# A change to a kernel

A Trainium2 kernel in raw Bass. Each change is traced through the code before it is run; then its result is given, and at the end why.

## The inputs

From the reference program:

~~~python
D_MODEL = 1024
BATCH = 1
SEQ = 1024
DEPTH = 2
POOL_WIDTH = 512
POOL_WINDOWS = (2, 4, 8, 16)
POOL_GROUP = POOL_WIDTH // len(POOL_WINDOWS)
CONV_WIDTH = 512
CONV_K = 3
AB_IN = 2 * POOL_WIDTH + 4 * CONV_WIDTH
AB_MIX = POOL_WIDTH + CONV_WIDTH
MLA_HEADS = 16
QK_NOPE = 64
QK_ROPE = 32
V_HEAD = 64
Q_LORA = 768
KV_LORA = 256
QK_HEAD = QK_NOPE + QK_ROPE
MLA_WIDTH = MLA_HEADS * V_HEAD
C_IN = Q_LORA + KV_LORA + QK_ROPE + MLA_WIDTH
ROPE_THETA = 10000.0
Q_BLOCK = 128
EPS = 1e-6
N_EVEN = (DEPTH + 1) // 2
N_ODD = DEPTH // 2
kernel_name = "hybrid_pool_shortconv_mla_trunk"
_drawn_inputs = setup_inputs
def setup_inputs(seed: int = 0) -> dict:
    key = jax.random.key(seed)
    ks = jax.random.split(key, 17)
    nrm = jax.random.normal
    f32 = jnp.float32
    x = nrm(ks[0], (BATCH, SEQ, D_MODEL), f32)
    offset = jax.random.randint(ks[1], (BATCH, 1), 0, 1024, dtype=jnp.int32)
    positions = (offset + jnp.arange(SEQ, dtype=jnp.int32)[None, :]).astype(jnp.int32)
    return {
        "x": x,
        "positions": positions,
        "norm_ab": 1.0 + 0.02 * nrm(ks[2], (N_EVEN, D_MODEL), f32),
        "w_in_ab": nrm(ks[3], (N_EVEN, D_MODEL, AB_IN), f32) * D_MODEL ** -0.5,
        "pool_w": nrm(ks[4], (N_EVEN, len(POOL_WINDOWS), POOL_GROUP, POOL_GROUP), f32) * POOL_GROUP ** -0.5,
        "pool_scale": 1.0 + 0.1 * nrm(ks[5], (N_EVEN, POOL_WIDTH), f32),
        "conv_w": nrm(ks[6], (N_EVEN, CONV_K, CONV_WIDTH), f32) * CONV_K ** -0.5,
        "w_out_ab": nrm(ks[7], (N_EVEN, AB_MIX, D_MODEL), f32) * AB_MIX ** -0.5,
        "norm_c": 1.0 + 0.02 * nrm(ks[8], (N_ODD, D_MODEL), f32),
        "w_in_c": nrm(ks[9], (N_ODD, D_MODEL, C_IN), f32) * D_MODEL ** -0.5,
        "q_lat_norm": 1.0 + 0.02 * nrm(ks[10], (N_ODD, Q_LORA), f32),
        "w_uq": nrm(ks[11], (N_ODD, Q_LORA, MLA_HEADS * QK_HEAD), f32) * Q_LORA ** -0.5,
        "kv_lat_norm": 1.0 + 0.02 * nrm(ks[12], (N_ODD, KV_LORA), f32),
        "w_ukv": nrm(ks[13], (N_ODD, KV_LORA, MLA_HEADS * (QK_NOPE + V_HEAD)), f32) * KV_LORA ** -0.5,
        "q_head_norm": 1.0 + 0.02 * nrm(ks[14], (N_ODD, QK_HEAD), f32),
        "k_head_norm": 1.0 + 0.02 * nrm(ks[15], (N_ODD, QK_HEAD), f32),
        "w_out_c": nrm(ks[16], (N_ODD, MLA_WIDTH, D_MODEL), f32) * MLA_WIDTH ** -0.5,
    }
def setup_inputs(seed=0):
    import zlib
    import numpy as np
    out = dict(_drawn_inputs(seed))
    spreads = {}
    factors = {'norm_ab': 3.122,
     'norm_c': 8.0,
     'q_lat_norm': 8.0,
     'kv_lat_norm': 8.0,
     'q_head_norm': 8.0,
     'k_head_norm': 8.0}
    for name, (base, spread) in spreads.items():
        noise = np.random.default_rng([zlib.crc32(name.encode()), seed]).standard_normal(out[name].shape)
        drawn = base * np.exp(spread * noise) if base else spread * noise
        out[name] = __import__('jax').numpy.asarray(drawn.astype(out[name].dtype))
    for name, factor in factors.items():
        out[name] = (out[name] * factor).astype(out[name].dtype)
    return out
~~~

## The kernel

This version passes the check below. Parts that the changes do not touch are left out, as marked.

~~~python
from contextlib import ExitStack
import concourse.bass as bass
import numpy as np
from concourse import mybir
F32 = mybir.dt.float32
F32R = mybir.dt.float32r
I32 = mybir.dt.int32
F16 = mybir.dt.float16
BF16 = mybir.dt.bfloat16
ACT = mybir.ActivationFunctionType
ALU = mybir.AluOpType
AX_X, AX_XY = mybir.AxisListType.X, mybir.AxisListType.XY
P = 128
# ... lines 14 to 17 left out
NK = D // P
# ... lines 19 to 23 left out
HEADS, NOPE, ROPE, VH = 16, 64, 32, 64
# ... lines 25 to 29 left out
KV_COLS = HEADS * (NOPE + VH)
Z_COL = Q_LORA + KV_LORA + ROPE
C_IN = Z_COL + HEADS * VH
# ... lines 33 to 41 left out
HPG = 4
VGROUPS = HEADS // HPG
V_TOP = 2.0 ** 14
KVG, QG = HPG * (NOPE + VH), HPG * QKH
GROUP_W = KKV * KVG + KQ * QG
PLAIN_GATES = 4
LATER_PAIRS = (KQ + KKV + NK - PLAIN_GATES) // 2
# ... lines 49 to 96 left out
class Joint:
    def __init__(self, nc, ctx, ring_at, w_place, lat_lo):
        def sem(name):
            return ctx.enter_context(nc.semaphore(f"joint_{name}"))
        def at(name, shape, dt, offset):
            return nc.alloc_sbuf_tensor_at(f"joint_{name}", shape, dt, offset=offset)
# ... lines 103 to 108 left out
        self.rstd_at = w_place + GROUP_W * 4 + (KQ + KKV) * S * 4
# ... lines 110 to 115 left out
        kv_hi = at("kv_hi0", [P, KKV, KVG], F32R, ring_at + tile)
        places = (ring_at + 2 * tile, ring_at + 5 * tile, self.rstd_at + S * 4)
        pairs = [at(f"uq_hi0_{n}", [P, 2, QG], F32R, place) for n, place in enumerate(places)]
# ... lines 119 to 125 left out
def front(nc, x_t, gamma, w_in, pool_w, pool_scale, conv_w, w_out, x1_t, gamma1, w_lat, positions, q_lat_g, kv_lat_g,
          q_head_g, k_head_g, w_ukv, w_uq, ident, arena, ring_at, w_place, banks, joint, y, latent, gate, rms_qkv, q_tab,
# ... lines 128 to 135 left out
    ROPE0 = Z0 + PLAIN_GATES
    TILES = ROPE0 + 1
    GATE_PAIRS = PAIRED + LAT // 2
    def at(name, shape, dt, offset):
        return nc.alloc_sbuf_tensor_at(f"front_{name}", shape, dt, offset=offset)
    def both(name, offset):
        return at(name, [P, RING, NK, P], F32, offset), at(f"{name}_lo", [P, RING, NK, P], F32R, offset)
    w, w_lo = both("w", ring_at)
    w_hi = at("w_hi", [P, RING, NK, P], F32R, ring_at + RING * NK * P * 4)
    ROW = S * 4
# ... lines 146 to 157 left out
    a_four_hi, a_four_lo = [at(f"a4_{n}", [P, 4, BANK], F16, ring_at + (n * RING + 1) * NK * P * 4) for n in (1, 0)]
    a_three_hi, a_three_lo = [at(f"a3_{n}", [P, 3, BANK], F16, ring_at + (n * RING + 2) * NK * P * 4) for n in (1, 0)]
# ... lines 160 to 171 left out
    u, za, hb, bb, cb, zb = [row(name, n) for n, name in enumerate(("u", "za", "hb", "bb", "cb", "zb"))]
    sums = at("sums", [P, 2, S], F32, w_place + 6 * ROW)
    d_hi, d_lo, rstd_all = row("d_hi", 8, F32R), row("d_lo", 9, F32R), at("rstd_all", [P, S], F32, joint.rstd_at)
# ... lines 175 to 180 left out
    spare = joint.rstd_at + ROW
    ring_row = [ring_at + n * ROW for n in range(2 * RING)]
    xg_at = {0: w_place + 7 * ROW, 4: w_place + 8 * ROW, 1: w_place + 9 * ROW, 5: w_place + 10 * ROW,
             2: w_place + 5 * ROW, 6: spare, 3: spare + ROW, 7: spare + 2 * ROW}
# ... lines 185 to 192 left out
    held = [at(f"held{n}", [P, S], F32, w_place + place * ROW) for n, place in enumerate((3, 4, 1, 5))]
# ... lines 194 to 197 left out
    set_even = at("set_even", [P, FORMS, 2, BANK], F16, spare)
    odd_at = [place + half * (ROW // 2) for place in (arena, arena + ROW, ring_row[0], ring_row[3]) for half in range(2)]
    set_odd = [at(f"set_odd{i}", [P, 2, BANK], F16, odd_at[i]) for i in range(FORMS)]
    later_snap = [at(f"later_snap{n}", [P, BANK], F32, place) for n, place in enumerate(
# ... lines 202 to 211 left out
    assert pw_at + 10 * TAB <= joint.rstd_at
# ... lines 213 to 219 left out
    warm = sb("warm", [P, NT])
# ... lines 221 to 241 left out
    gate_scaled = sem("gate_scaled")
    turned_in, last_scaled = sem("turned_in"), sem("last_scaled")
# ... lines 244 to 250 left out
    silued, d_ready, pool_ready, mixed = sem("silued"), sem("d_ready"), sem("pool_ready"), sem("mixed")
# ... lines 252 to 260 left out
    w_raw_in, lat_high, w_high, roped = sem("w_raw_in"), sem("lat_high"), sem("w_high"), joint.roped
    lat_hi, lat_lo = joint.lat_hi, joint.lat_lo
    EARLY_SPLIT = (1, 2, 3, 4, 0, KQ, KQ + 1, KQ - 1)
    SIX = 6
    STAGED0, RIGHT0 = 4 * CHUNKS, 6 * CHUNKS
    joint.row_in, joint.ones, joint.silued = x_in, ones, silued
    joint.form_high, joint.form_low, joint.snapped, joint.s_added = form_high, form_low, snapped, s_added
    joint.row_peak, joint.row_spread, joint.scale_set = row_peak, row_spread, scale_set
    RIGHT_PART = {0: 1, 3: 2, 5: 2, 1: 3, 2: 4, 4: 5, 6: 6}
    peaked, small_turned, topped, top_spread = sem("peaked"), sem("small_turned"), sem("topped"), sem("top_spread")
    dest = [u, za, hb, bb, cb, zb]
    Y_ORDER = [r * GROUPS + g for g in range(GROUPS) for r in range(2)]
    SPLIT_ORDER = [0, 1, 2, 4, 5, 6, 3, 7]
    Z_PART, PAIR_PARTS = (1, 5), ((0, 2), (3, 4))
    FIRST_FORMS = 3 * CHUNKS
    s_first = [sums[:, n // 2, n % 2 * BANK:(n % 2 + 1) * BANK] for n in range(4)]
    halves = [slice(0, BANK), slice(BANK, S)]
    STEPS = (slice(0, 1), slice(1, 2), slice(2, 3), slice(3, NK))
    first_k, later_k = STEPS[0], slice(1, NK)
    joint.act_high, joint.act_low, joint.act_done = act_high, act_low, RIGHT0 + SIX * CHUNKS
    joint.t_added, joint.t_done = t_added, STAGED0 + 4 * CHUNKS
# ... lines 282 to 287 stand in the diff
    def ring_bank(n):
        return n % RING if n < OUT0 else (n + 1) % RING
    def ring_use(n):
        return 1 if n < RING else 2 if n < OUT0 else 3 + (n - OUT0) // RING
    def weight(n, which):
        if RING <= n < RING + EARLY:
            return (early_w, early_hi, early_lo)[which][n - RING][:]
        return (w, w_hi, w_lo)[which][:, ring_slot(n)]
    def weight_rows(n):
        if n < OUT0:
            source, col = w_in, Z_PART[n // GROUPS] * MIX + n % GROUPS * P
        elif n < Z0:
            source, col = w_out, (n - OUT0) * P
        else:
            source, col = w_lat, LAT * P if n == ROPE0 else Z_COL + (n - Z0) * P
        return source.rearrange("(k p) c -> p k c", p=P)[:, :, col:col + P]
    def place_free(eng, n):
        if RING + EARLY <= n < OUT0:
            eng.wait_ge(proj_ready, ring_slot(n) + 1)
        elif n == OUT0:
            eng.wait_ge(proj_ready, OUT0)
# ... lines 309 to 312 left out
    def pair_columns(p, m):
# ... lines 314 to 317 left out
        return w_lat, Z_COL + (PLAIN_GATES + 2 * (p - GATE_PAIRS) + m) * P
# ... lines 319 to 358 left out
    def pair_dest(p, m):
# ... lines 360 to 363 left out
        return gate[:, PLAIN_GATES + 2 * (p - GATE_PAIRS) + m, :]
# ... lines 365 to 379 left out
    def sync(sp):
# ... lines 381 to 392 left out
        def load_pair(p):
# ... lines 394 to 402 left out
            elif p == PAIRED + 2:
                sp.wait_ge(act_low, RIGHT0 + SIX * CHUNKS)
                sp.wait_ge(silued, OUT0 + PLAIN_GATES - 1)
# ... lines 406 to 464 left out
        sp.wait_ge(silued, OUT0 + PLAIN_GATES)
# ... lines 466 to 474 left out
    def gpsimd(pool):
# ... lines 476 to 484 left out
        def left_sums(p):
# ... lines 486 to 493 left out
            if p == PAIRED + 1:
                pool.wait_ge(silued, OUT0 + 1)
# ... lines 496 to 520 left out
    def scalar(act):
# ... lines 522 to 524 left out
        nc.scalar.activation(warm[:], ones[:, :NT], ACT.Copy)
# ... lines 526 to 538 left out
        def x_split(k, cols=slice(0, S)):
            act.wait_ge(x_in[k], 16)
            nc.scalar.activation(act0_hi[:, k, cols], x[:, k, cols], ACT.Copy, scale=gam[:, k:k + 1]).then_inc(x_high, 1)
# ... lines 542 to 563 left out
        def pair_forms(p, which):
# ... lines 565 to 573 left out
            for i in which:
# ... lines 575 to 578 left out
                nc.scalar.activation(form_split(p, i, 0), form(p, i), ACT.Copy,
                                     scale=w_scale[:, p % 2:p % 2 + 1]).then_inc(form_high, 1)
        def snapshot(p, i):
# ... lines 582 to 584 left out
            nc.scalar.activation(snap_of(p, i), pair_bank(p, i), ACT.Copy, scale=unscale[:, p % 2:p % 2 + 1]).then_inc(snapped, 1)
        def last_quarter(p):
# ... lines 587 to 593 left out
            nc.scalar.activation(pair_dest(p, 1)[:, halves[0]], pair_bank(p, 6), ACT.Copy,
                                 scale=unscale[:, p % 2:p % 2 + 1]).then_inc(c21_done, 1)
# ... lines 596 to 600 left out
        def first_tap(g):
            act.wait_ge(ch_ready, g + 1)
            nc.scalar.activation(sums[:, 1], sums[:, 0], ACT.Copy, scale=cw[:, CONV_K - 1, g:g + 1]).then_inc(tapped, 1)
# ... lines 604 to 633 left out
        def paired():
# ... lines 635 to 637 left out
            for p in range(PAIRED):
# ... lines 639 to 650 left out
                if p == 1:
                    act.wait_ge(evacuated, OUT0)
                    nc.scalar.activation(y[:, OUT0 - 1, :], y[:, OUT0 - 1, :], ACT.Silu).then_inc(silued, 1)
                    high(OUT0)
                if p + 1 < PAIRED:
                    pair_forms(p + 1, range(FORMS))
                else:
                    for n in (1, 2):
                        high(OUT0 + n)
                    for i in range(3):
                        y_split(i)
                if p + 1 == PAIRED:
                    for i in range(3, 6):
                        y_split(i)
                last_quarter(p)
            y_split(6)
            first_tap(GROUPS - 1)
            y_split(7)
        def rights(c):
            act.wait_ge(later_scaled, 1)
            for part in range(SIX):
                if part >= 2:
                    act.wait_ge(t_added, STAGED0 + 4 * c + part - 1)
                nc.scalar.activation(right_split(c, part, 0), right_source(c, part), ACT.Copy,
                                     scale=later_scale[:, 0:1]).then_inc(act_high, 1)
# ... lines 676 to 683 stand in the diff
                act.wait_ge(c21_done, p + 1)
                if m in (0, KQ):
                    sq_dst = sq[:, 0 if m == 0 else 1, :]
                else:
                    sq_dst = squares[:]
                    earlier = m - 1 if m < KQ else m - 2
                    if earlier:
                        act.wait_ge(lat_summed, earlier)
                nc.scalar.activation(sq_dst, latent[:, m, :], ACT.Square).then_inc(lat_squared, 1)
        def latent_high(m):
            if m in (KQ - 1, KQ, KQ + 1):
                act.wait_ge(roped, 1)
            elif m == 0:
                act.wait_ge(form_low, FORMS * ALL_PAIRS)
            else:
                act.wait_ge(wide_read, 1)
            nc.scalar.activation(lat_hi[:, m, :], latent[:, m, :], ACT.Copy, scale=gam_lat[:, m:m + 1]).then_inc(lat_high, 1)
        def first_weights():
            act.wait_ge(w_raw_in, 16 * (KKV + KQ))
            for k in range(KKV):
                nc.scalar.activation(joint.kv_hi0[k], joint.kv_raw0[k], ACT.Copy).then_inc(w_high, 1)
            for k in range(KQ):
                nc.scalar.activation(joint.uq_hi0[k], joint.uq_raw0[k], ACT.Copy).then_inc(w_high, 1)
        def later_paired():
            for p in range(PAIRED, ALL_PAIRS):
# ... lines 709 to 713 left out
                if p == PAIRED:
                    plain_silu(PLAIN_GATES - 1)
# ... lines 716 to 719 left out
                if last_pair:
                    latent_high(0)
                snapshot(p, 1)
                if p == GATE_PAIRS - 1:
                    latent_high(2)
                if p == GATE_PAIRS:
                    latent_high(4)
                if last_pair:
                    for m in (KQ, KQ + 1):
                        latent_high(m)
                if late_square:
                    latent_squares(p - 1, [1])
                snapshot(p, 2)
                if p == PAIRED + 1:
                    act.wait_ge(reduced, 2)
                    nc.scalar.activation(trig[:], red[:], ACT.Sin).then_inc(trig_done, 1)
                if last_pair:
                    latent_high(KQ - 1)
                if not last_pair:
                    pair_forms(p + 1, range(FORMS))
# ... lines 740 to 751 stand in the diff
                continue
            if 2 <= n and not OUT0 - 2 <= n <= OUT0:
                high(n + 2)
            if n < OUT0:
                act.wait_ge(evacuated, n + 1)
                nc.scalar.activation(y[:, n, :], y[:, n, :], ACT.Silu).then_inc(silued, 1)
                if RING - 1 <= n < RING - 1 + CHUNKS:
                    first_forms(n - RING + 1)
                if n == OUT0 - 2:
                    pair_forms(0, range(FORMS))
            else:
                m = n - OUT0
                act.wait_ge(evacuated, n + 1)
                nc.scalar.activation(act1_hi[:, m, :], x1[m % RING][:], ACT.Copy,
                                     scale=gam1[:, m:m + 1]).then_inc(x1_high, 1)
                nc.scalar.activation(xg[m][:], x1[m % RING][:], ACT.Copy,
                                     scale=gam1[:, m:m + 1]).then_inc(xg_ready, 1)
                if m >= 2:
                    act.wait_ge(x1_added, max(1, m - 2))
                nc.scalar.activation(x1_sq[m % 2][:], x1[m % RING][:], ACT.Square).then_inc(x1_squared, 1)
# ... lines 772 to 782 left out
        for i in range(PLAIN_GATES - 1):
            plain_silu(i)
        later_paired()
    def vector(dve):
# ... lines 787 to 923 left out
        def pooled_out(g):
            dve.wait_ge(pool_ready, g + 1)
            dve.wait_ge(silued, g + 1)
# ... lines 927 to 929 left out
        def conv_out(g):
            dve.wait_ge(silued, GROUPS + g + 1)
# ... lines 932 to 954 left out
        def tables():
# ... lines 956 to 966 left out
            for which, tab in ((0, q_tab), (1, ktab)):
                g1, g2 = head_g[:, which, NOPE:NOPE + HALF], head_g[:, which, NOPE + HALF:]
                for n, (g, f) in enumerate(((g1, cos), (g2, sin), (g1, sin), (g2, cos))):
                    sign = -1.0 if tab is q_tab and n == 1 else 1.0
                    link(nc.vector.scalar_tensor_tensor(tab[:, n], f, sign, by_token(g), ALU.mult, ALU.mult))
        def rope_and_roots():
# ... lines 973 to 976 left out
            rsqrt(nc, link, rms_qkv[:], tmp[:], ms[:])
# ... lines 978 to 984 left out
            for n, part in enumerate((x1h, x2h, x1h, x2h)):
# ... lines 986 to 988 left out
            nc.vector.tensor_tensor(rms_v[:], rms_qkv[:, 1].unsqueeze(1).to_broadcast([P, VGROUPS, NT]),
# ... lines 990 to 1052 left out
        def late_gate(p, m):
# ... lines 1054 to 1056 left out
            nc.vector.tensor_tensor(dest_m, dest_m, rstd_all[:], ALU.mult).then_inc(
                gate_scaled if p == GATE_PAIRS else last_scaled, 1)
# ... lines 1059 to 1251 left out
    def tensor(pe):
# ... lines 1253 to 1418 left out
        for k in range(NK):
            for n, ks in enumerate(STEPS):
# ... lines 1421 to 1439 left out
                tile(n)
        later_paired()
    return sync, scalar, vector, gpsimd, tensor
class Output:
    PLAIN, PLACES_OF_ROWS = 2, 4
    OUT_PAIRS, CHUNKS = (NK - PLAIN) // 2, NK // 2
    PLACES = (slice(0, 2), slice(6, 8))
    POOLED_GATES, POOLED_CHUNKS = 6, 3
    T_FORMS = {1: 0, 2: 1, 4: 2, 6: 3}
    STAGED = (0, 1, 3, 2)
    R_TOP = 0.5
    def __init__(self, nc, ctx, arena, ring_at, w_place, joint, gate, w_out, x1_t, out_t, banks):
        def sem(name):
            return ctx.enter_context(nc.semaphore(f"out1_{name}"))
        def at(name, shape, dt, offset):
            return nc.alloc_sbuf_tensor_at(f"out1_{name}", shape, dt, offset=offset)
        tile, half, block = S * 4, S * 2, [P, NK // 2, P]
        big, spare = NK * tile, joint.rstd_at + tile
        self.nc, self.joint, self.gate, self.banks = nc, joint, gate, banks
        self.w_out, self.x1_t, self.out_t = w_out, x1_t, out_t
        self.gate_hl = [at(f"gate_hl{k}", [P, 2, S], F16, arena + (k + 1) % NK * tile) for k in range(NK)]
        self.t_hl = at("t_hl", [P, 4, 2, self.CHUNKS, BANK], F16, arena + big)
        self.w = at("w", [P, NK, NK, P], F32, arena + 3 * big)
        self.plain_hl = [at(f"plain_hl{m}", [P, 2, NK, P], F16, arena + 3 * big + m * tile) for m in range(self.PLAIN)]
        self.plain_raw = [at(f"plain{m}", [P, NK, P], F32, spare + 6 * 1024 + m * tile) for m in range(self.PLAIN)]
        self.mask_at = spare + 3 * 1024
        small = at("small", [P, 64], F32, spare + 5 * 1024)
        fields = iter(range(0, 64))
        def field(n):
            first = [next(fields) for _ in range(n)][0]
            return small[:, first:first + n]
        self.norms, self.total, self.root, self.v_top = field(NK + self.PLAIN), field(2), field(2), field(1)
        self.r_scale, self.r_unit, self.plain_scale, self.plain_unscale = field(1), field(1), field(1), field(1)
        self.o_scale = field(VGROUPS)
        self.w_row, self.w_size, self.w_scale, self.unscale = [field(self.OUT_PAIRS) for _ in range(4)]
        sum_places = (joint.rstd_at, ring_at + tile, ring_at + 4 * tile)
        self.sums = [[at(f"sums{q}_{n}", block, F32, place + (n if q or n < 3 else 2) * half)[:]
                      for n in range(4) if q or n != 2]
                     for q, place in enumerate(sum_places)]
        self.sums[0].insert(2, self.quarter_of(0, 1, 0))
        self.left = [at(f"left{q}", [P, FORMS, 2] + block[1:], F16, w_place + q * FORMS * half) for q in range(self.OUT_PAIRS)]
        self.pool_stage = at("pool_stage", [P, BANK], F32, w_place + GROUP_W * 4 + 30 * 1024)
        self.stage = [at(f"stage{n}", [P, BANK], F32, w_place + 2 * FORMS * half + n * half) for n in range(4)]
        res_at = (ring_at, ring_at + 3 * tile, spare + 6 * 1024, spare + 6 * 1024 + tile)
        self.res = [at(f"res{n}", [P, S], F32, res_at[n]) for n in range(self.PLACES_OF_ROWS)]
        self.proj = [banks[:, place].rearrange("p b c -> p (b c)") for place in self.PLACES]
        self.w_in = joint.row_in
        self.squared, self.spread, self.normed = sem("squared"), sem("spread"), sem("normed")
        self.plain_scaled = sem("plain_scaled")
        self.plain_high, self.plain_done, self.split_base = joint.hi_done, joint.lo_done, joint.split_done
        self.gated, self.gate_cast, self.gate_done = sem("gated"), sem("gate_cast"), sem("gate_done")
        self.a_high, self.a_done = sem("a_high"), sem("a_done")
        self.t_staged, self.t_cast, self.t_split = sem("t_staged"), sem("t_cast"), sem("t_split")
        self.t_added, self.t_base = joint.t_added, joint.t_done
        self.t_high, self.t_low, self.form_base = joint.act_high, joint.act_low, joint.act_done
        self.projected, self.proj_base = joint.proj_ready, joint.projected
        self.added, self.add_base = joint.evacuated, joint.taken_out
        self.res_in, self.stored = joint.x1_in + [sem("res_in")], joint.x1_stored + [sem("stored")]
        self.res_base = [16 * uses for uses in joint.x1_uses] + [0]
        self.halves = [slice(0, BANK), slice(BANK, S)]
    def rows_of(self, m):
        return self.w_out.rearrange("(k p) c -> p k c", p=P)[:, :, m * P:(m + 1) * P]
    def quarter_of(self, q, m, h):
        return self.w[:, self.PLAIN + 2 * q + m].rearrange("p (c h) d -> p h c d", h=2)[:, h]
    def form(self, q, i):
        if 1 <= i <= 4:
            return self.sums[q][{1: 0, 2: 1, 3: 3, 4: 2}[i]]
        return self.quarter_of(q, *{0: (0, 0), 5: (0, 1), 6: (1, 1)}[i])
# ... lines 1508 to 1517 left out
    def dest(self, q, m, h):
        return self.res[(self.PLAIN + 2 * q + m) % self.PLACES_OF_ROWS][:, self.halves[h]]
# ... lines 1520 to 1522 left out
    def load_plain(self, sp, m):
        sp.dma_start(self.plain_raw[m][:], self.rows_of(m)).then_inc(self.w_in[m], 16)
    def load_weights(self, sp, m):
        sp.dma_start(self.w[:, m], self.rows_of(m)).then_inc(self.w_in[m], 16)
    def load_residual(self, sp, m):
# ... lines 1528 to 1530 left out
        elif m >= self.PLAIN:
            sp.wait_ge(self.plain_done, self.split_base + self.PLAIN)
# ... lines 1533 to 1539 left out
    def store_pair(self, sp, q):
        m = self.PLAIN + 2 * q
        for done, (tile, c) in enumerate(((m, 1), (m + 1, 1), (m, 0))):
# ... lines 1543 to 1546 left out
    def gate_norm(self, act, k):
        act.wait_ge(self.joint.silued, 2 * NK)
        if k:
            act.wait_ge(self.squared, k)
        self.nc.scalar.activation(self.dump[:], self.gate[:, k, :], ACT.Square,
                                  accum_out=self.norms[:, k:k + 1]).then_inc(self.squared, 1)
    def weight_norm(self, act, m):
        act.wait_ge(self.w_in[m], 32)
        act.wait_ge(self.squared, NK + m)
        self.nc.scalar.activation(self.dump[:], self.plain_raw[m][:].rearrange("p k c -> p (k c)"), ACT.Square,
                                  accum_out=self.norms[:, NK + m:NK + m + 1]).then_inc(self.squared, 1)
    def spread_norms(self, pe, place):
        pe.wait_ge(self.squared, NK + self.PLAIN)
        self.nc.tensor.matmul(place, self.joint.ones[:], self.norms, start=True, stop=True).then_inc(self.spread, 1)
    def scales(self, dve, link, place, v_unscale):
        vector = self.nc.vector
        dve.wait_ge(self.spread, 1)
        link(vector.tensor_reduce(self.total[:, 0:1], place[:, 0:NK], AX_X, ALU.add))
        link(vector.tensor_reduce(self.total[:, 1:2], place[:, NK:], AX_X, ALU.add))
# ... lines 1566 to 1577 left out
    def pool_plain(self, pool, m):
        hi, lo, raw = self.plain_hl[m][:, 0], self.plain_hl[m][:, 1], self.plain_raw[m][:]
# ... lines 1580 to 1586 left out
    def pool_gate(self, pool, k):
        hi, lo, raw = self.gate_hl[k][:, 0], self.gate_hl[k][:, 1], self.gate[:, k, :]
# ... lines 1589 to 1592 left out
    def t_terms(self, c, f, t1, t2):
        low_k, top_k = self.gate[:, 2 * c, :], self.gate[:, 2 * c + 1, :]
# ... lines 1595 to 1609 left out
    def left_sums(self, pool, q):
        s_added, base = self.joint.s_added, 4 * (ALL_PAIRS + q)
        for m in range(2):
            pool.wait_ge(self.w_in[self.PLAIN + 2 * q + m], 32)
# ... lines 1614 to 1621 left out
    def gate_high(self, act, k, c):
        cols = self.halves[c]
        act.wait_ge(self.gated, 2 * k + c + 1)
        self.nc.scalar.activation(self.gate_hl[k][:, 0, cols], self.gate[:, k, cols], ACT.Copy).then_inc(self.a_high, 1)
    def gate_low(self, dve, k, c):
# ... lines 1627 to 1629 left out
        self.nc.vector.tensor_tensor(self.gate_hl[k][:, 1, cols], self.gate[:, k, cols], self.gate_hl[k][:, 0, cols],
# ... lines 1631 to 1644 left out
    def peak(self, dve, q):
        m = self.PLAIN + 2 * q
# ... lines 1647 to 1665 left out
    def forms_high(self, act, q):
# ... lines 1667 to 1669 left out
        for i in range(FORMS):
            if 1 <= i <= 4:
                act.wait_ge(self.joint.s_added, 4 * (ALL_PAIRS + q) + i)
            self.nc.scalar.activation(self.left[q][:, i, 0], self.form(q, i), ACT.Copy,
                                      scale=self.w_scale[:, q:q + 1]).then_inc(self.joint.form_high, 1)
# ... lines 1675 to 1691 left out
    def snapshot(self, dve, q, n):
        m, h = ((0, 0), (1, 1), (0, 1))[n]
        dve.wait_ge(self.joint.pair_ready, FORMS * (ALL_PAIRS + q) + n + 1)
        if n < 2:
            self.res_landed(dve, self.PLAIN + 2 * q + m)
# ... lines 1697 to 1718 left out
        joint, p = self.joint, ALL_PAIRS + q
# ... lines 1720 to 1738 left out
def heads_and_attention(nc, w_ukv, w_uq, arena2, ring_at, w_place, banks_ps, joint, rms_qkv, rms_v, q_tab, k_rope, k_rope_ss,
                        gain, qk_d, v_d, score_scale, v_unscale, ident, gate, out, keep):
    sb, ps, sem = phase(nc, "heads", keep)
    G = HEADS // HPG
    UNITS = G * NT
    XSLOTS, YSLOTS, VSLOTS, LAG = 8, 3, 4, 2
# ... lines 1745 to 1750 left out
    neg_max = sb("neg_max", [P, 2, NT])
    total = sb("total", [P, 2, NT])
    inv = sb("inv", [P, 2, NT])
    def at(name, shape, dt, offset):
        return nc.alloc_sbuf_tensor_at(f"heads_{name}", shape, dt, offset=offset)
    next_at = [arena2]
    def after(name, shape, dt=F32):
        size = int(np.prod(shape[1:])) * mybir.dt.size(dt)
        tile = at(name, shape, dt, next_at[0])
        next_at[0] += size
        return tile
    kv_hi1, uq_hi1 = after("kv_hi1", [P, KKV, KVG], F32R), after("uq_hi1", [P, KQ, QG], F32R)
    kv_at1 = next_at[0]
    kv_raw1, uq_raw1 = after("kv_raw1", [P, KKV, KVG]), after("uq_raw1", [P, KQ, QG])
    x, y = after("x", [P, XSLOTS - 1, 2, HPG, QKH]), after("y", [P, YSLOTS - 1, 2, HPG, BLK], F16)
    last_x, last_y = at("last_x", [P, 2, HPG, QKH], F32, ring_at), at("last_y", [P, 2, HPG, BLK], F16, ring_at + 3 * TILE)
    sq = after("sq", [P, 2, HPG * (NOPE + QKH)])
    prod = after("prod", [P, 4, HPG, HALF])
    ss, ss_add = after("ss", [P, 4, 2, HPG]), after("ss_add", [P, NT, 2, HPG])
    rs, tmp = after("rs", [P, 2, 4, 2, HPG]), after("tmp", [P, 4, 2, HPG])
    out.dump, warm = after("dump", [P, S], BF16), after("warm", [P, NT])
    mask = at("mask", [P, S], BF16, out.mask_at)
    assert next_at[0] <= arena2 + 2 * NK * S * 4, next_at[0]
    v = at("v", [P, VSLOTS, HPG, VH], F32, joint.rstd_at)
    def chunks_of(tile, count):
        return [tile[:, k, :] for k in range(count)]
    half = KKV * KVG * 4
    kv_hi = [joint.kv_hi0, chunks_of(kv_hi1, KKV)]
    uq_hi = [joint.uq_hi0, chunks_of(uq_hi1, KQ)]
    kv_raw = [joint.kv_raw0, chunks_of(kv_raw1, KKV)]
    uq_raw = [joint.uq_raw0, chunks_of(uq_raw1, KQ)]
    kv_lo = [joint.kv_lo0, chunks_of(at("kv_lo1", [P, KKV, KVG], F32R, kv_at1), KKV)]
    uq_lo = [joint.uq_lo0, chunks_of(at("uq_lo1", [P, KQ, QG], F32R, kv_at1 + half), KQ)]
    k_t = [at("k_t0", [P, 2, S], F16, ring_at + TILE), at("k_t1", [P, 2, S], F16, w_place + 2 * TILE)]
    q_t = [at("q_t0", [P, 2, S], F16, ring_at + 2 * TILE), at("q_t1", [P, 2, S], F16, arena2)]
    assert 3 * TILE <= GROUP_W * 4
    probs_big0 = at("probs_big0", [P, S], F32, ring_at + 4 * TILE)
    v2 = [at(f"v2{e}", [P, NT, 2 * VH], F16, ring_at + 5 * TILE + e * TILE // 2) for e in range(2)]
    v_st = at("v_st", [P, NT, 2 * VH], F32, w_place)
    probs_small = at("probs_small", [P, 2, BANK], F32, w_place + TILE)
    pt_hi = at("pt_hi", [P, PIECES, BANK], F16, lat_hi_at)
    pt_lo = at("pt_lo", [P, PIECES, BANK], F16, lat_hi_at + PIECES * BANK * 2)
    o_at = lat_hi_at + PIECES * BANK * 4
    o_raw = at("o_raw", [P, 2, 4, 2 * VH], F32, o_at)
    o_sum = at("o_sum", [P, 2, 4, VH], F32, o_at + 16 * VH * 4)
    o_pair = at("o_pair", [P, 2, NT, 2 * VH], F32, o_at + 24 * VH * 4)
    probs_big = [probs_big0, at("probs_big1", [P, S], F32, o_at + 56 * VH * 4)]
    assert o_at + 56 * VH * 4 + S * 4 <= lat_hi_at + (KQ + KKV) * S * 4
# ... lines 1799 to 1809 left out
    v_stored = [sem(f"v_stored{e}") for e in range(VSLOTS)]
# ... lines 1811 to 1833 left out
    def kv_view(u):
        return kv_ps[:, u % 2].rearrange("p (h d) -> p h d", h=HPG)
    def q_view(u):
        return q_ps[:, u % 2, :QG].rearrange("p (h d) -> p h d", h=HPG)
    def k_squares(u):
        return sq[:, u % 2, :HPG * NOPE].rearrange("p (h d) -> p h d", h=HPG)
    def q_squares(u):
        return sq[:, u % 2, HPG * NOPE:].rearrange("p (h d) -> p h d", h=HPG)
# ... lines 1842 to 1848 left out
    def k_turned(eng, w):
        eng.tensor_tensor(x_slot(w)[:, 1, :, NOPE:], k_rope[:, w % NT, :].unsqueeze(1).to_broadcast([P, HPG, ROPE]),
                          roots(w, 1).to_broadcast([P, HPG, ROPE]), ALU.mult)
    def times_gain(eng, w):
        nope = x_slot(w)[:, 0, :, :NOPE]
        eng.tensor_tensor(nope, nope, gain[:].unsqueeze(1).to_broadcast([P, HPG, NOPE]), ALU.mult)
    N = HEADS * NT
    def tile_of(n):
        return divmod(n, NT)[0], ORDER[n % NT]
    def pieces(i):
        return [range(b, min(b + 4, i + 1)) for b in range(0, i + 1, 4)]
    PER_HEAD = sum(len(pieces(i)) for i in range(NT))
    def piece_no(n, k):
        h, p = divmod(n, NT)
        return PER_HEAD * h + sum(len(pieces(ORDER[x])) for x in range(p)) + k
    def turn_step(pair, c):
        return 2 * NT * (pair + 1) - 1 + BEHIND + TURN_LAG + (c if pair < PAIRS - 1 else 0)
    banks, n_banks = {}, 0
    for n in range(N + BEHIND + TURN_LAG + 1):
        if n < N:
            for k in range(len(pieces(tile_of(n)[1]))):
                banks[n_banks] = (pt_low, piece_no(n, k) + 1)
                banks[("piece", n, k)] = n_banks
                n_banks += 1
        for pair in range(PAIRS):
            for c in range(2):
                if n == turn_step(pair, c):
                    banks[n_banks] = (gated, 2 * pair + c + 1)
# ... lines 1877 to 1883 stand in the diff
            eng.wait_ge(*banks[use - 3])
        return use % 3
    def scores(i, lo, hi):
        return (s_big if i >= 4 else s_small)[:, lo:hi]
    def probs(n, lo, hi):
        big = tile_of(n)[1] >= 4
        return probs_big[n // 2 % 2][:, lo:hi] if big else probs_small[:, n // 2 % 2, lo:hi]
    def group_tiles(tile, g):
        half = 1 if g % 2 == 0 else 0
        return tile.rearrange("p (a c b) -> p a c b", a=2, c=2)[:, :, half, :]
    def pair_tiles(pair, g, e):
        half = 1 if g % 2 == 0 else 0
        return o_pair[:, pair % 2, :, e * VH:(e + 1) * VH].rearrange("p (a c b) d -> p a c b d", a=2, c=2)[:, :, half]
    def o_slot(i):
        return i // 4 * 2 + i % 2
    def sync(sp):
        def load_group(g):
            if g == 1:
                joint.all_products(sp)
            else:
                sp.wait_ge(q_ready, (g - 1) * NT)
# ... lines 1905 to 1909 left out
        def store_v(u):
            g, t = divmod(u, NT)
            sp.wait_ge(v_done, u + 1)
            sp.dma_start(v_d[t * P:(t + 1) * P, g * HPG * VH:(g + 1) * HPG * VH],
                         v[:, u % VSLOTS].rearrange("p h d -> p (h d)")).then_inc(v_stored[u % VSLOTS], 16)
        def store_qk(w):
            g, t = divmod(w, NT)
            sp.wait_ge(y_high, w + 1)
            if w < LATE_LOW:
                sp.wait_ge(y_low, w + 1)
            else:
                sp.wait_ge(y_low_late, w - LATE_LOW + 1)
            sp.dma_start(qk_d[t * P:(t + 1) * P, :, g * HPG * BLK:(g + 1) * HPG * BLK],
                         y_slot(w).rearrange("p q h d -> p q (h d)")).then_inc(y_stored[w % YSLOTS], 16)
        def load_k(h):
            sp.dma_start_transpose(k_t[h % 2][:], qk_d[:, 1, h * BLK:(h + 1) * BLK]).then_inc(qk_in[h % 2], 16)
        def load_q(h):
            sp.dma_start_transpose(q_t[h % 2][:], qk_d[:, 0, h * BLK:(h + 1) * BLK]).then_inc(qk_in[h % 2], 16)
        def load_v(h):
            sp.dma_start(v_st[:], by_tile(v_d)[:, :, h * VH:(h + 2) * VH]).then_inc(v_in, 16)
        def group_stored(g):
            for e in range(YSLOTS):
                sp.wait_ge(y_stored[e], 16 * len(range(e, NT * (g + 1), YSLOTS)))
            for e in range(VSLOTS):
                sp.wait_ge(v_stored[e], 16 * (NT // VSLOTS) * (g + 1))
        load_group(1)
        for m in range(out.PLAIN):
            out.load_plain(sp, m)
        for u in range(UNITS):
            g, t = divmod(u, NT)
            if t == 0 and 1 <= g < G - 1:
                load_group(g + 1)
            if g == G - 1 and t == 1:
                group_stored(0)
                sp.wait_ge(q_ready, (G - 1) * NT)
                load_k(0)
            if g == G - 1 and t == 2:
                load_q(0)
            if g == G - 1 and t == 4:
                load_k(1)
            if g == G - 1 and t == 6:
                load_v(0)
            store_v(u)
            if u == UNITS - 1:
                sp.wait_ge(q_ready, UNITS)
                load_q(1)
            if 0 <= split_in(u) < LATE_LOW:
                store_qk(split_in(u))
        sp.wait_ge(q_ready, UNITS)
        for h in range(2, HEADS):
            if h % HPG == 0:
                group_stored(h // HPG)
            sp.wait_ge(s_ready, NT * (h - 1))
            load_k(h)
            load_q(h)
            if out.PLAIN <= h - HPG < NK:
                out.load_weights(sp, h - HPG)
# ... lines 1967 to 1973 left out
        for m in range(out.PLAIN):
# ... lines 1975 to 1983 left out
    def scalar(act):
# ... lines 1985 to 1992 left out
            else:
                act.wait_ge(cleared, 1)
            nc.scalar.activation(y_slot(w)[:, :, :, :QKH], x_slot(w), ACT.Copy).then_inc(y_high, 1)
        def exponentials(n):
            h, i = tile_of(n)
            row = probs(n, 0, (i + 1) * P)
            act.wait_ge(s_free, n + 1)
            nc.scalar.activation(row, row, ACT.Exp, bias=neg_max[:, h % 2, i:i + 1], scale=-1.0,
                                 accum_out=total[:, h % 2, i:i + 1]).then_inc(exp_done, 1)
        def high(n, k):
            width = len(pieces(tile_of(n)[1])[k]) * P
            q = piece_no(n, k)
            act.wait_ge(pt_ready, q + 1)
            if q >= PIECES:
                act.wait_ge(pv_done, q - PIECES + 1)
            nc.scalar.activation(pt_hi[:, q % PIECES, :width], t_ps[:, banks[("piece", n, k)] % 3, :width],
                                 ACT.Copy).then_inc(pt_high, 1)
        def copy_out(g):
            act.wait_ge(pv_done, piece_no(4 * g + 3, len(pieces(ORDER[(4 * g + 3) % NT])) - 1) + 1)
            if g >= 2:
# ... lines 2013 to 2020 stand in the diff
            act.wait_ge(kv_ready, u + 1)
            if u >= VSLOTS:
                act.wait_ge(v_stored[u % VSLOTS], 16 * (u // VSLOTS))
            nc.scalar.activation(v[:, u % VSLOTS], kv_view(u)[:, :, NOPE:], ACT.Copy,
                                 scale=rms_v[:, g, t:t + 1]).then_inc(v_done, 1)
            if u >= XSLOTS:
                act.wait_ge(y_low, u - XSLOTS + 1)
            nc.scalar.activation(x_slot(u)[:, 1, :, :NOPE], kv_view(u)[:, :, :NOPE], ACT.Copy, scale=rms_kv)
            if u >= 2:
                act.wait_ge(reduced, u - 1)
            nc.scalar.activation(k_squares(u), kv_view(u)[:, :, :NOPE], ACT.Square,
                                 scale=rms_kv).then_inc(kv_squared, 1)
            act.wait_ge(q_ready, u + 1)
            nc.scalar.activation(x_slot(u)[:, 0], q_view(u), ACT.Copy, scale=rms_q)
            nc.scalar.activation(q_squares(u), q_view(u), ACT.Square, scale=rms_q).then_inc(q_squared, 1)
# ... lines 2036 to 2041 stand in the diff
                    out.gate_norm(act, n)
                else:
                    out.weight_norm(act, n - NK)
            if u == UNITS - 2:
                for n in range(AHEAD):
                    exponentials(n)
            if 0 <= split_in(u) < LATE_LOW:
                head_split(split_in(u))
        act.wait_ge(out.normed, 1)
        for n in range(N + BEHIND):
            if n < N:
                for k in range(len(pieces(tile_of(n)[1]))):
                    high(n, k)
            if n + AHEAD < N:
                exponentials(n + AHEAD)
            if n >= BEHIND and (n - BEHIND) % 4 == 3:
                copy_out((n - BEHIND) // 4)
            for w in range(LATE_LOW, UNITS):
                if n == late_step(w):
                    head_split(w)
            if n == N:
# ... lines 2063 to 2076 left out
    def vector(dve):
# ... lines 2078 to 2103 left out
        def scale(w):
            q, k = x_slot(w)[:, 0], x_slot(w)[:, 1, :, :NOPE]
            nc.vector.tensor_tensor(q, q, roots(w, 0).to_broadcast([P, HPG, QKH]), ALU.mult)
            nc.vector.tensor_tensor(k, k, roots(w, 1).to_broadcast([P, HPG, NOPE]), ALU.mult).then_inc(scaled, 1)
# ... lines 2108 to 2132 left out
        def gating(pair, c):
            g = gate[:, pair, c * BANK:(c + 1) * BANK]
# ... lines 2135 to 2137 left out
        link(nc.vector.tensor_copy(ss_add[:, :, 1], k_rope_ss[:].unsqueeze(2).to_broadcast([P, NT, HPG])))
        for u in range(UNITS):
# ... lines 2140 to 2151 left out
            if 0 <= scaled_in(u) < LATE:
                scale(scaled_in(u))
# ... lines 2154 to 2156 left out
            if u == NORM_UNIT + 1:
                out.scales(dve, link, t_ps[:, 0, 0:NK + out.PLAIN], v_unscale)
# ... lines 2159 to 2199 left out
        for m in range(out.PLAIN):
# ... lines 2201 to 2222 left out
    def gpsimd(pool):
        link = Chain(pool, multiplied)
        def finish(w):
# ... lines 2226 to 2230 left out
            else:
                pool.wait_ge(rooted, w // QUAD + 1)
                k_turned(nc.gpsimd, w)
                nc.gpsimd.tensor_tensor(k, k, roots(w, 1).to_broadcast([P, HPG, NOPE]), ALU.mult)
                link(nc.gpsimd.tensor_tensor(q, q, roots(w, 0).to_broadcast([P, HPG, QKH]), ALU.mult))
            times_gain(nc.gpsimd, w)
            halves = q[:, :, NOPE:].rearrange("p h (b d) -> p b h d", b=2)
            for a in range(2):
                ins = nc.gpsimd.tensor_tensor(
                    prod[:, 2 * a:2 * a + 2], halves,
                    q_tab[:, 2 * a:2 * a + 2, t, :].unsqueeze(2).to_broadcast([P, 2, HPG, HALF]), ALU.mult)
# ... lines 2242 to 2249 left out
        def split_v(h):
# ... lines 2251 to 2254 left out
            st = v_st[:, :, e * VH:(e + 1) * VH]
            nc.gpsimd.tensor_copy(v2[e][:, :, :VH], st).then_inc(v_high, 1)
            pool.wait_ge(v_high, h + 1)
            nc.gpsimd.tensor_tensor(v2[e][:, :, VH:], st, v2[e][:, :, :VH], ALU.subtract).then_inc(v_low, 1)
        def scale_out(g):
# ... lines 2260 to 2263 left out
            nc.gpsimd.tensor_tensor(o_sum[:, g % 2], raw[:, :, :VH], raw[:, :, VH:], ALU.add).then_inc(o_summed, 1)
# ... lines 2265 to 2268 left out
            nc.gpsimd.tensor_tensor(
                pair_tiles(pair, g, e), o_sum[:, g % 2].rearrange("p (a b) d -> p a b d", a=2),
                group_tiles(inv[:, h % 2], g).unsqueeze(3).to_broadcast([P, 2, 2, VH]),
# ... lines 2272 to 2322 left out
    def tensor(pe):
# ... lines 2324 to 2337 left out
        def transposes(n, k):
# ... lines 2339 to 2346 left out
            for r, j in enumerate(pieces(tile_of(n)[1])[k]):
                last = nc.tensor.transpose(t_ps[:, b, r * P:(r + 1) * P], probs(n, j * P, (j + 1) * P), ident[:])
            last.then_inc(pt_ready, 1)
        def product(n, k):
# ... lines 2351 to 2362 left out
            for r, j in enumerate(pieces(i)[k]):
                blk = slice(r * P, (r + 1) * P)
                nc.tensor.matmul(out, pt_hi[:, q % PIECES, blk], v2[e][:, j, :], start=(j == 0), stop=False)
                last = nc.tensor.matmul(out[:, :VH], pt_lo[:, q % PIECES, blk], v2[e][:, j, :VH],
# ... lines 2367 to 2374 left out
        for u in range(UNITS):
# ... lines 2376 to 2380 left out
            if u == NORM_UNIT:
                out.spread_norms(pe, t_ps[:, 0, 0:NK + out.PLAIN])
# ... lines 2383 to 2449 left out
def hybrid_trunk(nc, x_t, positions, norm_ab, w_in_ab, pool_w, pool_scale, conv_w, w_out_ab, norm_c, w_in_c,
# ... lines 2451 to 2453 left out
    v_d = nc.dram_tensor("v_scratch", [S, HEADS * VH], F32, kind="Internal").ap()
    with ExitStack() as keep:
# ... lines 2456 to 2462 left out
        rms_qkv = sb("rms_qkv", [P, 2, NT])
# ... lines 2464 to 2466 left out
        BIG = NK * S * 4
# ... lines 2468 to 2471 left out
        latent, gate = big(3, "latent"), big(2, "gate")
        w_shape = (P, NK, NK, P)
        with ExitStack() as layers:
            sb("arena23", [P, 2, NK, S], F32, layers)
            ring_at = base + 4 * BIG
            w_place = -(-(ring_at + 6 * NK * P * 4) // 32) * 32
            joint = Joint(nc, layers, ring_at, w_place, big(3, "lat_lo", F32R))
            sb("ring_and_work", [P, (joint.rstd_at + S * 4 + SPARE - nc.sbuf_base) // 4], F32, layers)
            banks = layers.enter_context(nc.psum_tensor("banks", [P, 8, BANK], F32))
            first = front(nc, x_t, norm_ab[0], w_in_ab[0], pool_w[0], pool_scale[0], conv_w[0], w_out_ab[0], x1_t,
                          norm_c[0], w_in_c[0], positions[0], q_lat_norm[0], kv_lat_norm[0], q_head_norm, k_head_norm,
                          w_ukv[0], w_uq[0], ident, base, ring_at, w_place, banks, joint, big(1, "y"), latent, gate,
                          rms_qkv, q_tab, k_rope, k_rope_ss, gain, score_scale, rms_v, v_unscale, layers)
            out = Output(nc, layers, base, ring_at, w_place, joint, gate, w_out_c[0], x1_t, out_t, banks)
            second = heads_and_attention(nc, w_ukv[0], w_uq[0], base, ring_at, w_place, banks, joint, rms_qkv,
                                         rms_v, q_tab, k_rope, k_rope_ss, gain, qk_d, v_d, score_scale, v_unscale, ident,
                                         gate, out, layers)
# ... lines 2489 to 2524 left out
~~~

## The check

Each version is built for the chip and then run in the instruction-level simulator with its race detector on. The run must end, and the outputs must be finite and agree with the reference within bounds. A version can fail by a data race, a semaphore race, a deadlock, NaN or inf, wrong values, a read of memory that it has not written, or a refusal by the build. The simulator fills memory that was never written with NaN and refuses most reads of bytes that still belong to an earlier tile. The race detector takes semaphore waits and drains, with what follows from them, as order. Queue order serves between TensorE's matmuls and transposes, except in the row-tile case below; on another engine it does not order a compute instruction's write after an earlier compute instruction's read, whatever the distance. It also counts as data races, when nothing orders them, two engines on one PSUM bank and 32-partition quadrant, reads included; two matmuls from different row tiles of one tiling mode into one bank and quadrant; and two Pool instructions in which different Q7 cores both read or both write the same 16 partitions, the cores being counted from each operand's start partition. A wait on an engine's compute instruction covers its earlier compute instructions. Most reads of SBUF or PSUM bytes last written under another tensor's name are refused, padding included.

## Change 1, to the kernel above

~~~diff
--- before.py
+++ after.py
@@ -282,6 +282,7 @@
     joint.hi_done, joint.lo_done, joint.split_done = hi_done, lo_done, TILES - RING + len(STEPS)
     joint.projected, joint.taken_out = TILES, ROPE0
     joint.x1_in, joint.x1_stored = x1_in, x1_stored
+    joint.gate_scaled, joint.last_scaled = gate_scaled, last_scaled
     joint.x1_uses = [len(range(n, OUT_TILES, RING)) for n in range(RING)]
     def ring_slot(n):
         return n if n < RING else (n + 2) % RING if n < OUT0 else (n + 1) % RING
@@ -676,8 +677,6 @@
         def plain_silu(i):
             act.wait_ge(evacuated, Z0 + i + 1)
             nc.scalar.activation(gate[:, i, :], held[i][:], ACT.Silu).then_inc(silued, 1)
-        def gate_silu(i):
-            nc.scalar.activation(gate[:, i, :], gate[:, i, :], ACT.Silu).then_inc(silued, 1)
         def latent_squares(p, which):
             for m in [2 * (p - PAIRED) + i for i in which]:
                 act.wait_ge(c_done, 3 * (p + 1))
@@ -740,12 +739,6 @@
                 else:
                     first_weights()
                 last_quarter(p)
-            act.wait_ge(gate_scaled, 2)
-            for m in range(2):
-                gate_silu(PLAIN_GATES + m)
-            act.wait_ge(last_scaled, 2)
-            for m in range(2):
-                gate_silu(PLAIN_GATES + 2 + m)
         for n in range(Z0):
             if n == OUT0 - 1:
                 paired()
@@ -1877,7 +1870,7 @@
                     banks[("turn", pair, c)] = n_banks
                     n_banks += 1
     SPLIT_HEAD = 8
-    NORMS, NORM_UNIT = (1, 3, 7, 8, 9, 11, 15, 16, 17, 19), 24
+    NORMS, NORM_UNIT, EXP_UNIT = (4, 7, 8, 9, 11, 15, 16, 17, 19, 23), 24, 27
     def bank_free(eng, key):
         use = banks[key]
         if use >= 3:
@@ -2013,8 +2006,11 @@
                 act.wait_ge(o_summed, g - 1)
             nc.scalar.activation(o_raw[:, g % 2], o_ps[:, g % 2], ACT.Copy,
                                  scale=out.o_scale[:, g // (2 * HPG):g // (2 * HPG) + 1]).then_inc(o_copied, 1)
+        def late_silu(n):
+            act.wait_ge(joint.gate_scaled if n < 2 else joint.last_scaled, n % 2 + 1)
+            tile = gate[:, PLAIN_GATES + n, :]
+            nc.scalar.activation(tile, tile, ACT.Silu).then_inc(joint.silued, 1)
         joint.all_products(act)
-        nc.scalar.activation(warm[:], rms_qkv[:, 0], ACT.Exp, scale=0.0)
         for u in range(UNITS):
             g, t = divmod(u, NT)
             rms_q, rms_kv = rms_qkv[:, 0, t:t + 1], rms_qkv[:, 1, t:t + 1]
@@ -2036,6 +2032,10 @@
             if g + 1 < G:
                 for chunk in when.get(t, ()):
                     weight_high(g + 1, chunk)
+            if u < NK - PLAIN_GATES:
+                late_silu(u)
+            if u == EXP_UNIT:
+                nc.scalar.activation(warm[:], rms_qkv[:, 0], ACT.Exp, scale=0.0)
             if u in NORMS:
                 n = NORMS.index(u)
                 if n < NK:
~~~

### Trace

1. Hunks, in order.
 - Line 285: `joint.gate_scaled, joint.last_scaled = gate_scaled, last_scaled` exports two semaphores of the front.
 - Line 676: `gate_silu` is removed from the front's scalar function.
 - Line 740: after the last later pair, the waits `act.wait_ge(gate_scaled, 2)` and `act.wait_ge(last_scaled, 2)` go, with the four SiLUs on `gate[:, 4..7, :]` that raised `silued` from 12 to 16.
 - Line 1877: `NORMS` becomes (4, 7, 8, 9, 11, 15, 16, 17, 19, 23), `NORM_UNIT` stays 24, and `EXP_UNIT` = 27 is new.
 - Line 2013: `late_silu(n)` is added on the scalar queue of the heads phase, and the warm `Exp` before the unit loop goes.
 - Line 2036: `late_silu(u)` runs for u = 0..3, after that unit's evacuations, and the warm `Exp` runs at u = 27.

2. Names. `late_silu` uses `joint.silued`, already set by `joint.row_in, joint.ones, joint.silued = x_in, ones, silued`. `front` is called before `heads_and_attention`, so the two new attributes exist. `gate` and `PLAIN_GATES` (module constant 4) are in scope. `NK - PLAIN_GATES` is 8 - 4 = 4, so tiles 4, 5, 6, 7 are covered once each. All operands are fp32 SBUF, legal for ScalarE.

3. Are the late waits the right ones? `late_gate` ends with `.then_inc(gate_scaled if p == GATE_PAIRS else last_scaled, 1)`, so two increments land on each. n = 0 waits `gate_scaled` 1, n = 1 waits 2, n = 2 waits `last_scaled` 1, n = 3 waits 2. If `late_gate` runs m = 0 then m = 1, each wait covers its tile. The calls are left out, but in either order this concerns `gate` only. The front's ScalarE writes to these tiles precede the VectorE multiply that each SiLU waits for.

4. The `silued` count. The front makes 8 SiLUs on `y` and 4 plain ones: `range(PLAIN_GATES - 1)` gives 3 and `plain_silu(PLAIN_GATES - 1)` the fourth. That is 12. The printed front waits ask at most `OUT0 + PLAIN_GATES` = 12, so none of them waits for the moved SiLUs. `gate_norm` asks `2 * NK` = 16. It first runs at u = 4, after `late_silu(3)` at u = 3, so the sixteenth increment is already issued on the same queue. With the old `NORMS` it would have been met at u = 1 with only 14 issued, which is why the tuple moved. No deadlock here.

5. The norms chain. There are ten entries: u = 4, 7, 8, 9, 11, 15, 16, 17 give gate norms 0..7, and u = 19, 23 give weight norms 0 and 1. `gate_norm` waits `squared >= k`; `weight_norm` waits 8 and 9. At u = 23 the last increment makes 10. TensorE asks `NK + PLAIN` = 10 at u = 24. Could that close a cycle? ScalarE at u = 23 needs `kv_ready` and `q_ready` 24, products of TensorE's unit 23; `reduced` 22; `y_low` 16. All belong to units before 24, so the slack shrinks but no cycle is visible. `out.scales` at unit 25 waits `spread`, so it is after all norms.

6. Readers of the gate tiles. `gating` on VectorE comes after `out.scales` in VectorE's program; that waits `spread`, which follows `squared` = 10, which follows `silued` = 16. The printed gate readers stand behind the SiLUs.

7. The warm `Exp`. It writes `warm`, which no printed line reads. The first real exponentials stand at `UNITS - 2` = 30, after u = 27. The Trainium skill's ScalarE activation page says a load is placed before every activation that needs one, so moving it changes time only.

8. The removed waits did a second job: before, ScalarE entered the heads phase only after `last_scaled` reached 2, hence after VectorE's last `late_gate`. Which heads writes by ScalarE relied on that? `late_gate` does `nc.vector.tensor_tensor(dest_m, dest_m, rstd_all[:], ALU.mult)`, reading all of `rstd_all`. That tile is `at("rstd_all", [P, S], F32, joint.rstd_at)`: 1024 × 4 = 4096 bytes from `joint.rstd_at`. The heads phase has `v = at("v", [P, VSLOTS, HPG, VH], F32, joint.rstd_at)`: 4 × 4 × 64 × 4 = 4096 bytes at the same place. The two tiles coincide byte for byte.

9. Unit 0 by hand. ScalarE runs `joint.all_products(act)`, then `act.wait_ge(kv_ready, 1)`. u < `VSLOTS`, so no `v_stored` wait. Then it writes `v[:, 0]`, bytes 0..1023 of `rstd_all`. Only later in the same iteration comes `late_silu(0)`, and it waits `gate_scaled` 1, which says nothing of the last pair. u = 1 writes bytes 1024..2047, then waits `gate_scaled` 2. u = 2 writes 2048..3071, then waits `last_scaled` 1. u = 3 writes 3072..4095, and only then waits `last_scaled` 2. So all four `v` slots are written before ScalarE waits for `last_scaled` 2.

10. Does something else order them? `all_products` is a `Joint` method with its body left out, but `last_scaled` was never on `joint` before this change and the method is unaltered, so it cannot wait on that name through `joint`. Its name points to TensorE products. `kv_ready` comes from TensorE, whose operands are `lat_hi`, `lat_lo` and the first weights, all possible without the gate multiply. The `roped` increment that gates `latent_high` is needed within the last pair, before that pair is finished.

11. When can the last `late_gate` run? Tile m = 1 has its first half written by ScalarE's `last_quarter(p)`, the last thing ScalarE does in `later_paired`. Right after it, ScalarE now goes to the heads. The multiply follows that on VectorE, so it truly lies beside the first heads units. TensorE's waits for low splits or PSUM banks are left out; an order through TensorE would exist only if TensorE waited, directly or through another engine, on the last `late_gate` or on a VectorE instruction issued after it. No printed line shows one. TensorE's products may well take longer than the multiplies, but elapsed time is not order for the detector.

12. Other ScalarE writes. `x_slot`, `sq` and `out.dump` lie in the arena, where no printed `late_gate` operand lies. Only `v` meets `rstd_all`.

13. Weighing. The counts of `silued`, `squared` and the scaled semaphores close, and the gate tiles are ordered. What stays open is the write of `v[:, 0]` at u = 0 against VectorE's read of `rstd_all` in the last `late_gate`: same bytes, two engines, and the wait that separated them now stands behind the write. The forecast is a data race at the first `v` write; it would be averted only by an unprinted wait through TensorE on the last `late_gate` or later VectorE work.

Verdict before the run: it fails with a data race (chance of passing: 27 in 100).

### Result

The version read memory that it had not written, or went out of bounds.

~~~text
RuntimeError: Attempt to read data for sbuf tensor front_rstd_all_121 (id: 90) accessed memory that's potentially conflicting with
  - heads_v_250 (line 1748, 
~~~

## Trying a fix

Steps 8 and 9 found this: `front_rstd_all_121` is the tile the last `late_gate` reads, and `heads_v_250` is `v` at the same `joint.rstd_at`. ScalarE needs `last_scaled` 2 before its first `v` write. The message is cut after "line 1748,".

~~~diff
--- before.py
+++ after.py
@@ -2012,4 +2012,5 @@
             nc.scalar.activation(tile, tile, ACT.Silu).then_inc(joint.silued, 1)
         joint.all_products(act)
+        act.wait_ge(joint.last_scaled, 2)
         for u in range(UNITS):
             g, t = divmod(u, NT)
~~~

The wait puts every `v` write after both multiplies of the last pair, and so after their reads of `rstd_all`. It also covers the `x_slot` and `sq` writes, as the old wait did. The multiplies need nothing from the heads units of ScalarE, so no cycle is expected. The four SiLUs stay in the units and the warm `Exp` at 27. A left-out wait on `silued`, or another reuse beside the moved instructions, is the remaining risk. Chance of passing: 85 in 100.

The patched version passed the check.

The run confirms that the restored wait ends the refusal; the patched version was not run on a chip. It cures the fault: `v[:, 0]` is ScalarE's first printed heads write, so the wait adds little order beyond what `v` needs. It gives up the overlap of ScalarE's first heads units with the last pair's multiplies, while the moved SiLUs and warm `Exp` stay. Another place to mend is the offset of `v`.

## Why change 1 failed

The deciding rule is the check's: most reads of bytes last written under another tensor's name are refused. Before the change, the wait at the end of the front kept every heads write on ScalarE behind VectorE's last `late_gate` multiply. The printed part of the message names no instruction; that a wait on `last_scaled` alone ends the refusal points to a `late_gate` multiply as the reader.

On a chip (not run) the multiply could take values of `v` as roots and spoil the gates. The Trainium skill's architecture page calls unsynchronised access by parallel engines to the same memory a real hazard.

The trace in hindsight. Steps 8 and 9 hold and decide the case. Step 13 went wrong in naming the result: "the forecast is a data race at the first `v` write".

It assumed that a missing order between two engines is reported as a race. The tiles bear different names, so what was left to ask is what the read returns if a slot is written first. The two `at(...)` lines and the rule on names give the refusal.

Step 12 is too broad in saying that `x_slot` lies in the arena: `x` has only `XSLOTS - 1` = 7 slots there, and `last_x`, by its name and shape the eighth, stands at `ring_at`. It does not touch `rstd_all`, so the step's conclusion about `v` holds. The patched version passed with the one wait put back, so no second fault showed.

To carry over. When a change moves a wait later on a queue, list the writes that now precede it and compare their offsets with tiles still being read or written. Where bytes overlap and no other wait gives the order, the check can report a data race or, if the tiles have different names, refuse a read that comes after the other tile's write.
